# Second-layer FFN rewritten as seven block products per hidden tile (Winograd's 2×2 scheme), with its own weight pools and bank deal

A Trainium2 kernel in Tile, reviewed for correctness before it was run.

## The reference

~~~python
import jax, jax.numpy as jnp
from jax import lax
import numpy as np
D_MODEL = 1024
BATCH = 1
SEQ = 512
DEPTH = 2
GRID_W = 64
CTX_LEN = 256
N_HEADS = 16
HEAD_DIM = D_MODEL // N_HEADS
NA_ROWS = 8
NA_COLS = 16
CONV_WIDTH = 3
FFN_HIDDEN = -(-8 * D_MODEL // (3 * 256)) * 256
EPS = 1e-6
NEG_INF = -1e30
kernel_name = "hybrid_conv_natten_prefix_dit"
def _rms_norm(x, g):
    xf = x.astype(jnp.float32)
    y = xf * lax.rsqrt(jnp.mean(xf * xf, axis=-1, keepdims=True) + EPS)
    return (y * g.astype(jnp.float32)).astype(x.dtype)
def _modulate(h, shift, scale):
    return h * (1 + scale) + shift
def _swiglu(h, w_in, w_out):
    gate, up = jnp.split(h @ w_in, 2, axis=-1)
    return (jax.nn.silu(gate) * up) @ w_out
def _short_conv_mixer(h, w_in, conv_w, w_out):
    b_gate, c_gate, u = jnp.split(h @ w_in, 3, axis=-1)
    z = c_gate * u
    n = z.shape[1]
    pad = CONV_WIDTH // 2
    zp = jnp.pad(z, ((0, 0), (pad, pad), (0, 0)))
    zc = sum(conv_w[j] * zp[:, j:j + n] for j in range(CONV_WIDTH))
    return (b_gate * zc) @ w_out
def _qkv_heads(h, w_qkv, g_q, g_k):
    q, k, v = jnp.split(h @ w_qkv, 3, axis=-1)
    shp = h.shape[:-1] + (N_HEADS, HEAD_DIM)
    return _rms_norm(q.reshape(shp), g_q), _rms_norm(k.reshape(shp), g_k), v.reshape(shp)
def _neighbourhood_attention(h, hc, w_qkv, g_q, g_k, rpb, w_out, with_ctx_out):
    bsz, n, _ = h.shape
    rows = n // GRID_W
    kh = min(NA_ROWS, rows)
    scale = HEAD_DIM ** -0.5
    q, k, v = _qkv_heads(h, w_qkv, g_q, g_k)
    qc, kc, vc = _qkv_heads(hc, w_qkv, g_q, g_k)
    q_g = q.reshape(bsz, rows, GRID_W, N_HEADS, HEAD_DIM)
    k_g = k.reshape(bsz, rows, GRID_W, N_HEADS, HEAD_DIM)
    v_g = v.reshape(bsz, rows, GRID_W, N_HEADS, HEAD_DIM)
    col = jnp.arange(GRID_W)
    col_start = jnp.clip(col - NA_COLS // 2, 0, GRID_W - NA_COLS)
    col_ok = (col[None, :] >= col_start[:, None]) & (col[None, :] < col_start[:, None] + NA_COLS)
    dc = jnp.clip(col[None, :] - col[:, None] + NA_COLS - 1, 0, 2 * NA_COLS - 2)
    def row_block(r):
        r_start = jnp.clip(r - kh // 2, 0, rows - kh)
        q_r = lax.dynamic_index_in_dim(q_g, r, axis=1, keepdims=False)
        k_r = lax.dynamic_slice_in_dim(k_g, r_start, kh, axis=1)
        v_r = lax.dynamic_slice_in_dim(v_g, r_start, kh, axis=1)
        dr = r_start + jnp.arange(kh) - r + NA_ROWS - 1
        bias = rpb[:, dr][:, :, dc].astype(jnp.float32)
        bias = jnp.where(col_ok[None, None], bias, NEG_INF).transpose(0, 2, 1, 3)
        s_win = jnp.einsum('bqhd,brkhd->bhqrk', q_r, k_r,
                           preferred_element_type=jnp.float32) * scale + bias[None]
        s_ctx = jnp.einsum('bqhd,bchd->bhqc', q_r, kc,
                           preferred_element_type=jnp.float32) * scale
        s = jnp.concatenate([s_win.reshape(bsz, N_HEADS, GRID_W, kh * GRID_W), s_ctx], axis=-1)
        p = jax.nn.softmax(s, axis=-1).astype(v.dtype)
        p_win = p[..., :kh * GRID_W].reshape(bsz, N_HEADS, GRID_W, kh, GRID_W)
        p_ctx = p[..., kh * GRID_W:]
        return (jnp.einsum('bhqrk,brkhd->bqhd', p_win, v_r)
                + jnp.einsum('bhqc,bchd->bqhd', p_ctx, vc))
    o = lax.map(row_block, jnp.arange(rows))
    o = jnp.moveaxis(o, 0, 1).reshape(bsz, n, D_MODEL)
    y = o @ w_out
    if not with_ctx_out:
        return y, None
    sc = jnp.einsum('bqhd,bkhd->bhqk', qc, kc, preferred_element_type=jnp.float32) * scale
    pc = jax.nn.softmax(sc, axis=-1).astype(vc.dtype)
    oc = jnp.einsum('bhqk,bkhd->bqhd', pc, vc).reshape(bsz, hc.shape[1], D_MODEL)
    return y, oc @ w_out
def setup_inputs(seed: int = 0) -> dict:
    key = jax.random.key(seed)
    ks = jax.random.split(key, 18)
    D = D_MODEL
    n_conv = (DEPTH + 1) // 2
    n_attn = DEPTH // 2
    def nrm(k, shape):
        return jax.random.normal(k, shape, jnp.float32)
    def lin(k, shape, fan_in, gain=1.0):
        return nrm(k, shape) * (gain * fan_in ** -0.5)
    def norm_gain(k, shape):
        return 1.0 + 0.05 * nrm(k, shape)
    return {
        "x": nrm(ks[0], (BATCH, SEQ, D)),
        "c": nrm(ks[1], (BATCH, D)),
        "ctx": nrm(ks[2], (BATCH, CTX_LEN, D)),
        "c_ctx": nrm(ks[3], (D,)),
        "w_ada": lin(ks[4], (DEPTH, D, 6 * D), D, 0.5),
        "b_ada": 0.02 * nrm(ks[5], (DEPTH, 6 * D)),
        "norm_mix": norm_gain(ks[6], (DEPTH, D)),
        "norm_ffn": norm_gain(ks[7], (DEPTH, D)),
        "conv_w_in": lin(ks[8], (n_conv, D, 3 * D), D),
        "conv_w": lin(ks[9], (n_conv, CONV_WIDTH, D), CONV_WIDTH),
        "conv_w_out": lin(ks[10], (n_conv, D, D), D),
        "attn_w_qkv": lin(ks[11], (n_attn, D, 3 * D), D),
        "attn_q_norm": norm_gain(ks[12], (n_attn, HEAD_DIM)),
        "attn_k_norm": norm_gain(ks[13], (n_attn, HEAD_DIM)),
        "attn_rpb": 0.02 * nrm(ks[14], (n_attn, N_HEADS, 2 * NA_ROWS - 1, 2 * NA_COLS - 1)),
        "attn_w_out": lin(ks[15], (n_attn, D, D), D),
        "ffn_w_in": lin(ks[16], (DEPTH, D, 2 * FFN_HIDDEN), D),
        "ffn_w_out": lin(ks[17], (DEPTH, FFN_HIDDEN, D), FFN_HIDDEN),
    }
def reference(x, c, ctx, c_ctx, w_ada, b_ada, norm_mix, norm_ffn,
              conv_w_in, conv_w, conv_w_out,
              attn_w_qkv, attn_q_norm, attn_k_norm, attn_rpb, attn_w_out,
              ffn_w_in, ffn_w_out):
    for i in range(DEPTH):
        update_ctx = i < DEPTH - 1
        j = i // 2
        mod = jax.nn.silu(c) @ w_ada[i] + b_ada[i]
        mod_c = jax.nn.silu(c_ctx) @ w_ada[i] + b_ada[i]
        sh1, sc1, g1, sh2, sc2, g2 = jnp.split(mod[:, None, :], 6, axis=-1)
        sh1c, sc1c, g1c, sh2c, sc2c, g2c = jnp.split(mod_c, 6, axis=-1)
        h = _modulate(_rms_norm(x, norm_mix[i]), sh1, sc1)
        hc = _modulate(_rms_norm(ctx, norm_mix[i]), sh1c, sc1c)
        if i % 2 == 0:
            y = _short_conv_mixer(h, conv_w_in[j], conv_w[j], conv_w_out[j])
            yc = _short_conv_mixer(hc, conv_w_in[j], conv_w[j], conv_w_out[j]) if update_ctx else None
        else:
            y, yc = _neighbourhood_attention(h, hc, attn_w_qkv[j], attn_q_norm[j], attn_k_norm[j],
                                             attn_rpb[j], attn_w_out[j], update_ctx)
        x = x + g1 * y
        x = x + g2 * _swiglu(_modulate(_rms_norm(x, norm_ffn[i]), sh2, sc2), ffn_w_in[i], ffn_w_out[i])
        if update_ctx:
            ctx = ctx + g1c * yc
            ctx = ctx + g2c * _swiglu(_modulate(_rms_norm(ctx, norm_ffn[i]), sh2c, sc2c),
                                      ffn_w_in[i], ffn_w_out[i])
    return x
_drawn_inputs = setup_inputs
def setup_inputs(seed=0):
    import zlib
    import numpy as np
    out = dict(_drawn_inputs(seed))
    spreads = {}
    factors = {'ctx': 2.89, 'norm_ffn': 2.809, 'attn_q_norm': 8.0, 'attn_k_norm': 8.0, 'attn_rpb': 200.0}
    for name, (base, spread) in spreads.items():
        noise = np.random.default_rng([zlib.crc32(name.encode()), seed]).standard_normal(out[name].shape)
        drawn = base * np.exp(spread * noise) if base else spread * noise
        out[name] = __import__('jax').numpy.asarray(drawn.astype(out[name].dtype))
    for name, factor in factors.items():
        out[name] = (out[name] * factor).astype(out[name].dtype)
    return out
~~~

## The kernel before

This version passed the check below.

Parts that the change does not touch are left out, as marked.

~~~python
from contextlib import ExitStack, nullcontext
import numpy as np
import concourse.bass as bass
import concourse.tile as tile
from concourse import mybir
from concourse._compat import with_exitstack
F32 = mybir.dt.float32
F32R = mybir.dt.float32r
AF = mybir.ActivationFunctionType
ALU = mybir.AluOpType
AX = mybir.AxisListType
P = 128
D = 1024
KT = D // P
NX = 512
NC = 256
NH = 16
HD = 64
HID = 2816
HT = HID // P
EPS = 1e-6
BIG = 1e30
V_BADA, V_NMIX, V_NFFN, V_CONV, V_C, V_CC, V_QN, V_KN = 0, 96, 112, 128, 152, 160, 168, 169
V_N = 170
C_ID, C_IND, C_MASK = 0, 128, 160
MASK_AT = {0: (0, 192), 1: (192, 256), 2: (192, 256), 3: (448, 192)}
C_SEL = C_MASK + 640
C_N = C_SEL + 128
@with_exitstack
def dit_kernel(
    ctx: ExitStack,
    tc: tile.TileContext,
    xT: bass.AP,
    ctxT: bass.AP,
    vec: bass.AP,
    cst: bass.AP,
    w_ada: bass.AP,
    conv_w_in: bass.AP,
    conv_w_out: bass.AP,
    attn_w_qkv: bass.AP,
    rpb: bass.AP,
    attn_w_out: bass.AP,
    ffn_w_in: bass.AP,
    ffn_w_out: bass.AP,
    outT: bass.AP,
):
    nc = tc.nc
    const = ctx.enter_context(tc.tile_pool(name="const", bufs=1))
    xr = ctx.enter_context(tc.tile_pool(name="xr", bufs=1))
    hx = ctx.enter_context(tc.tile_pool(name="hx", bufs=1))
    wp = ctx.enter_context(tc.tile_pool(name="wp", bufs=3))
    nrm = ctx.enter_context(tc.tile_pool(name="nrm", bufs=2))
    psum = ctx.enter_context(tc.tile_pool(name="psum", bufs=1, space=bass.MemoryType.PSUM))
    rings, turn = {}, {}
    def deal(**uses):
        rings.clear()
        rings.update(uses)
    def bank(use, name):
        ring = rings[use]
        turn[use] = turn.get(use, -1) + 1
        return psum.tile([P, 512], F32, name=name, tag=f"b{ring[turn[use] % len(ring)]}")
    vt = const.tile([P, V_N], F32, name="vt")
    nc.sync.dma_start(out=vt, in_=vec)
    ct = const.tile([P, C_SEL], F32, name="ct")
    nc.scalar.dma_start(out=ct[:, :C_MASK], in_=cst[:, :C_MASK])
    ident = ct[:, C_ID:C_ID + P]
    ind = ct[:, C_IND:C_IND + 32]
    sel = const.tile([P, P], F32R, name="sel")
    sel_raw = nrm.tile([P, P], F32, name="sel_raw", tag="y", bufs=1)
    nc.scalar.dma_start(out=sel_raw, in_=cst[:, C_SEL:])
    nc.vector.tensor_copy(out=sel, in_=sel_raw)
    ones = const.tile([P, 32], F32, name="ones")
    nc.vector.memset(ones, 1.0)
    ones2 = const.tile([P, 2, 32], F32, name="ones2")
    nc.vector.memset(ones2, 0.0)
    nc.vector.memset(ones2[:, 0, 0:1], 1.0)
    nc.vector.memset(ones2[:, 1, 1:2], 1.0)
    eps = const.tile([P, 1], F32, name="eps")
    nc.vector.memset(eps, EPS)
    pick = const.tile([P, 4], F32, name="pick")
    nc.gpsimd.memset(pick, 0.0)
    for j in range(4):
        nc.gpsimd.memset(pick[32 * j:32 * j + 1, j:j + 1], 1.0)
    mod = [const.tile([P, 2, 48], F32, name=f"mod{i}") for i in range(2)]
    gains = {(0, 0): const.tile([P, 2, KT], F32, name="gain00")}
    x_t = [xr.tile([P, NX], F32, name=f"x{f}") for f in range(KT)]
    cc = [xr.tile([P, NX], F32, name=f"c{f}", tag=f"o{f}") for f in range(KT // 2)]
    c_t = [cc[f % 4][:, f // 4 * NC:(f // 4 + 1) * NC] for f in range(KT)]
    class Group:
        def __init__(self, key, tiles, cond, c0, n):
            self.key, self.cond, self.c0, self.n = key, cond, c0, n
            self.tiles = [t[:, c0:c0 + n] for t in tiles]
        def of(self, operand):
            return [[t[:, self.c0:self.c0 + self.n] for t in part] for part in operand]
    X, C = Group("x", x_t, 0, 0, NX), Group("c", c_t, 1, 0, NC)
    XA, XB = Group("x", x_t, 0, 0, NX // 2), Group("x", x_t, 0, NX // 2, NX // 2)
    FULL = {"x": X, "c": C}
    def in_order(inst):
        return tc.keep_in_program_order(inst)
    def load_set():
        return tc.keep_in_program_order(nc.scalar.add_instruction(mybir.InstLoadActFuncSet(
            name=nc.get_next_instruction_name(), engine=mybir.EngineType.Activation, act_func_set_id=6)))
    def behind(inst, prev):
        tc.add_manual_dep(inst, prev.name, mybir.DependencyInfo(
            mybir.DependencyClass.NoSync, mybir.DependencyReason.DATA), reason="order")
    def split(hi, lo, src, after=None, ordered=False):
        pinned = in_order if ordered else lambda m: m
        a = pinned(nc.scalar.copy(out=hi, in_=src))
        b = pinned(nc.vector.tensor_tensor(out=lo, in0=src, in1=hi.bitcast(F32), op=ALU.subtract))
        for m, prev in zip((a, b), after or ()):
            behind(m.ins, prev)
        return a.ins, b.ins
    hold = {}
    class Stream:
        def __init__(self, items, ahead=1):
            self.items, self.ahead, self.i, self.done, self.blocks = items, ahead, 0, [], {}
            self.hold = dict(hold)
            hold.clear()
        def _emit(self):
            key, half, src, nk, wide = self.items[len(self.done)]
            if key not in self.blocks:
                raw = wp.tile([P, 2048], F32, name="raw", tag="raw")
                raw_v = raw[:, :nk * wide].rearrange("p (k c) -> p k c", k=nk)
                nc.sync.dma_start(out=raw_v, in_=src)
                self.blocks = {k: v for k, v in self.blocks.items() if k[0] == key[0]}
                self.blocks[key] = raw_v
            s = self.blocks[key][:, :, half * P:(half + 1) * P]
            wh = wp.tile([P, 8 * P], F32R, name="wh", tag="wh")
            wl = wp.tile([P, 8 * P], F32R, name="wl", tag="wl")
            wh_v = wh[:, :nk * P].rearrange("p (k c) -> p k c", k=nk)
            wl_v = wl[:, :nk * P].rearrange("p (k c) -> p k c", k=nk)
            split(wh_v, wl_v, s, self.hold.get(len(self.done)))
            self.done.append([(wh_v[:, k, :], wl_v[:, k, :]) for k in range(nk)])
        def next(self):
            while len(self.done) < min(len(self.items), self.i + 1 + self.ahead):
                self._emit()
            w = self.done[self.i]
            self.done[self.i] = None
            self.i += 1
            return w
    def block(key, w, r0, nk, c0):
        src = w[r0:r0 + nk * P, c0:c0 + 256].rearrange("(k p) c -> p k c", p=P)
        return [(key, half, src, nk, 256) for half in range(2)]
    def single(key, w, r0, nk, c0):
        return [(key, 0, w[r0:r0 + nk * P, c0:c0 + P].rearrange("(k p) c -> p k c", p=P), nk, P)]
    def mm3_steps(outs, ws, hi, lo, step=0, first=True, last=True):
        nk = len(hi)
        for k in range(nk):
            for i, (part, src) in enumerate(((0, hi), (1, hi), (0, lo)) if len(outs) > 1 else ((0, hi), (0, lo), (1, hi))):
                for ps, w in zip(outs, ws):
                    m = nc.tensor.matmul(ps, w[k][part], src[k], start=(first and k == i == 0),
                                         stop=(last and k == nk - 1 and i == 2))
                    if mm3_steps.pin or mm3_steps.pin_all:
                        in_order(m)
                        mm3_steps.pin = False
                    if k == i == 0:
                        mm3_steps.begun.append(m.ins)
                    mm3_steps.last = m.ins
            if step and k % step == step - 1 and k < nk - 1:
                yield k
    mm3_steps.begun, mm3_steps.pin, mm3_steps.pin_all = [], False, False
    def mm3(outs, ws, hi, lo, hooks=None, first=True, last=True):
        mm3_steps.begun = []
        for k in mm3_steps(outs, ws, hi, lo, 1 if hooks else 0, first, last):
            if hooks and k in hooks:
                hooks[k]()
                mm3_steps.pin = True
    class Ada:
        def __init__(self, pool, cs):
            self.pool, self.cs = pool, cs
            self.steps = [(i, q, half) for i in range(2) for q in range(4 if i == 0 else 0, 12) for half in range(2)]
            self.pos, self.todo = 0, []
        def first_load(self, k0, n, part):
            nk = 8 // n
            raw = wp.tile([P, 2048], F32, name="raw", tag="raw")
            raw = raw.rearrange("p (k w c) -> p k w c", k=nk, w=2)
            for w in range(2):
                c0 = w * D + k0 * P
                in_order(nc.sync.dma_start(
                    out=raw[:, :, w, :], in_=w_ada[0, part * nk * P:(part + 1) * nk * P, c0:c0 + n * P].rearrange(
                        "(k p) c -> p k c", p=P)))
            return raw
        def first_sum(self, n, part, raw):
            nk, wd = 8 // n, n // 2 * P
            if part == 0:
                self.ps = bank("ada", "ada_ps")
            for j in range(4):
                for k in range(part * nk, part * nk + nk):
                    kk = k - part * nk
                    in_order(nc.tensor.matmul(
                        self.ps[32 * j:32 * j + 32, :wd], self.cs[:, k, :], raw[:, kk, j // 2, j % 2 * wd:(j % 2 + 1) * wd],
                        start=(k == 0), stop=(k == KT - 1)))
        def first_finish(self, k0, n):
            wd = n // 2 * P
            row = nrm.tile([P, 512], F32, name="row", tag="row", bufs=1)
            nc.scalar.copy(out=row[:, :wd], in_=self.ps[:, :wd])
            tp = bank("ada", "ada_tp")
            for s in range(n // 2):
                in_order(nc.tensor.transpose(out=tp[:, s * P:(s + 1) * P], in_=row[:, s * P:(s + 1) * P],
                                             identity=ident))
            tv = tp[:, :wd].rearrange("p (s w j m) -> p w j s m", s=n // 2, w=2, j=2)
            def cols(v):
                return v.rearrange("p (w k) -> p w k", w=2)[:, :, k0:k0 + n].rearrange("p w (j s) -> p w j s", j=2)
            for cond in range(2):
                nc.vector.tensor_tensor(out=cols(mod[0][:, cond, 0:16]), in0=tv[:, :, :, :, cond],
                                        in1=cols(vt[:, V_BADA:V_BADA + 16]), op=ALU.add)
                nc.vector.scalar_tensor_tensor(
                    out=gains[(0, 0)][:, cond, k0:k0 + n], in0=mod[0][:, cond, 8 + k0:8 + k0 + n], scalar=1.0,
                    in1=vt[:, V_NMIX + k0:V_NMIX + k0 + n], op0=ALU.add, op1=ALU.mult)
        def also(self):
            self.flush()
            self.step()
        def step(self, n=1):
            for _ in range(n):
                if self.pos < len(self.steps):
                    self._step(*self.steps[self.pos])
                    self.pos += 1
        def _step(self, i, q, half):
            raw = wp.tile([P, 2048], F32, name="raw", tag="raw")
            raw = raw.rearrange("p (k c) -> p k c", k=4)
            nc.sync.dma_start(out=raw, in_=w_ada[i, half * 512:(half + 1) * 512, q * 512:(q + 1) * 512].rearrange(
                "(k p) c -> p k c", p=P))
            both = i == 0 or q < 4
            if half == 0:
                self.flush()
                self.acc = [self.pool.tile([P, 512], F32, name=f"aa{c}", tag=f"aa{c}{q % 2}", bufs=1) for c in range(1 + both)]
            for kk in range(4):
                k = half * 4 + kk
                for c in range(1 + both):
                    w = self.cs[:, k, c:c + 1]
                    acc = self.acc[c]
                    if c == 0:
                        if k == 0:
                            nc.vector.tensor_scalar(out=acc, in0=raw[:, kk, :], scalar1=w, scalar2=None, op0=ALU.mult)
                        else:
                            nc.vector.scalar_tensor_tensor(out=acc, in0=raw[:, kk, :], scalar=w, in1=acc,
                                                           op0=ALU.mult, op1=ALU.add)
                    elif k == 0:
                        nc.scalar.activation(out=acc, in_=raw[:, kk, :], func=AF.Copy, scale=w)
                    else:
                        pr = nrm.tile([P, 512], F32, name="pr", tag="t")
                        nc.scalar.activation(out=pr, in_=raw[:, kk, :], func=AF.Copy, scale=w)
                        nc.gpsimd.tensor_tensor(out=acc, in0=acc, in1=pr, op=ALU.add)
            if half == 0:
                return
            self.todo.append((i, q, both, self.acc))
        def flush(self):
            if len(self.todo) < 2:
                return
            two, self.todo = self.todo, []
            i, q, both, _ = two[0]
            self.ps = bank("ada", "ada_ps")
            for c in range(1 + both):
                for j, (_, _, _, accs) in enumerate(two):
                    in_order(nc.tensor.matmul(self.ps[32 * j:32 * j + 32, :], ones2[:, c, :], accs[c],
                                              start=(c == 0), stop=(c == both)))
            self.finish(i, q // 2)
        def finish(self, i, g):
            row = nrm.tile([P, 512], F32, name="row", tag="row", bufs=1)
            nc.scalar.copy(out=row[0:64, :], in_=self.ps[0:64, :])
            tp = bank("ada", "ada_tp")
            for s in range(4):
                in_order(nc.tensor.transpose(out=tp[:, s * 64:(s + 1) * 64], in_=row[0:64, s * P:(s + 1) * P],
                                             identity=ident[0:64, 0:64]))
            tv = tp[:, 0:256].rearrange("p (s j m) -> p j s m", s=4, j=2)
            ba = vt[:, V_BADA + i * 48 + g * 8:V_BADA + i * 48 + g * 8 + 8].rearrange("p (j s) -> p j s", j=2)
            conds = range(2 if i == 0 or g < 2 else 1)
            for cond in conds:
                nc.vector.tensor_tensor(
                    out=mod[i][:, cond, g * 8:g * 8 + 8].rearrange("p (j s) -> p j s", j=2),
                    in0=tv[:, :, :, cond], in1=ba, op=ALU.add)
            if g not in (1, 4):
                return
            which = 0 if g == 1 else 1
            base = V_NMIX if which == 0 else V_NFFN
            gt = const.tile([P, 2, KT], F32, name=f"gain{i}{which}")
            for cond in conds:
                nc.vector.scalar_tensor_tensor(
                    out=gt[:, cond, :], in0=mod[i][:, cond, g * 8:g * 8 + 8], scalar=1.0,
                    in1=vt[:, base + i * KT:base + (i + 1) * KT], op0=ALU.add, op1=ALU.mult)
            gains[(i, which)] = gt
    def modv(i, cond, which, f):
        return mod[i][:, cond, which * 8 + f:which * 8 + f + 1]
    def newton(v, y):
        nc.vector.tensor_tensor(out=v, in0=v, in1=y, op=ALU.mult)
        nc.vector.scalar_tensor_tensor(out=v, in0=v, scalar=-0.5, in1=y, op0=ALU.mult, op1=ALU.mult)
        return nc.vector.scalar_tensor_tensor(out=y, in0=v, scalar=1.5, in1=y, op0=ALU.add, op1=ALU.mult)
    def rsqrt(v, y):
        nc.scalar.activation(out=y, in_=v, func=AF.Ln)
        nc.scalar.activation(out=y, in_=y, func=AF.Exp, scale=-0.5)
        newton(v, y)
    def operand(key):
        n = FULL[key].n
        return [[hx.tile([P, n], F32R, name=f"h{key}{part}{f}", tag=f"h{key}{part}{f}") for f in range(KT)]
                for part in "hl"]
    class Norm:
        def __init__(self, grp, i, which, slot, apart=1):
            self.grp, self.i, self.which, self.slot, self.apart, self.parts = grp, i, which, slot, apart, []
            self.a = nrm.tile([P, grp.n], F32, name=f"acc{slot}", tag=f"acc{slot}", bufs=1)
            self.bc, self.done = None, {}
        def square(self, f, eng):
# ... lines 302 to 308 left out
            sq = nrm.tile([P, NX], F32, name="sq", tag="sq")[:, :n]
# ... lines 310 to 317 left out
        def stats(self, use="mm", ordered=True, urgent=False):
            ch = self.grp.n // 4
            v = nrm.tile([P, P], F32, name="v", tag="v", bufs=1)[:, :ch]
            self.y = nrm.tile([P, P], F32, name="y", tag="y", bufs=1)[:, :ch]
            with tc.high_priority() if urgent else nullcontext():
# ... lines 323 to 333 left out
                self.ready = (e.ins, newton(v, self.y).ins)
        def spread(self, use="mm", ordered=True):
            ch = self.grp.n // 4
            self.bc = bank(use, "bc")
# ... lines 338 to 342 left out
        def apply(self, out, use="mm", ordered=True, urgent=False, tiles=range(KT)):
# ... lines 344 to 346 left out
            with tc.high_priority() if urgent else nullcontext():
# ... lines 348 to 350 left out
                for f in tiles:
                    t = nrm.tile([P, NX], F32, name="t", tag="t")[:, :n]
# ... lines 353 to 358 left out
                    self.done[f] = (a.ins, b.ins)
    def residual_tile(i, gate, f, grp, w, src, norm, hooks=None):
        hi, lo = grp.of(src)
        ps = bank("mm", "ps")[:, :grp.n]
        mm3([ps], [w], hi, lo, hooks)
        residual_add(i, gate, f, grp, ps, norm)
    def residual_add(i, gate, f, grp, ps, norm):
        nc.vector.scalar_tensor_tensor(out=grp.tiles[f], in0=ps, scalar=modv(i, grp.cond, gate, f),
                                       in1=grp.tiles[f], op0=ALU.mult, op1=ALU.add)
        if norm is not None:
            norm.square(f, nc.gpsimd)
    def residual(stream, i, gate, groups, srcs, norms=None, out=None, use="ada", along=None):
        tail = 2 if len(groups) == 2 and norms else 0
        ws = {}
# ... lines 373 to 387 left out
    def swiglu(tmp, ap_, i, groups, hs, chunks, ada=None, begin=None, norms=None, out=None, end=None, begin_norm=None):
# ... lines 389 to 400 left out
        def gate(g, pg, pu, srcs):
            n = groups[g].n
            sg = tmp.tile([P, NX], F32, name="sg", tag="ta")[:, :n]
            nc.scalar.activation(out=sg, in_=pg[:, :n], func=AF.Silu)
            nc.vector.tensor_tensor(out=sg, in0=pu[:, :n], in1=sg, op=ALU.mult)
            ah = ap_.tile([P, n], F32R, name=f"ah{g}", tag=f"ah{g}")
            al = ap_.tile([P, n], F32R, name=f"al{g}", tag=f"al{g}")
# ... lines 408 to 470 left out
    with ExitStack() as l0:
        tmp = l0.enter_context(tc.tile_pool(name="tmp0", bufs=2))
        ap0 = l0.enter_context(tc.tile_pool(name="ap0", bufs=8))
        cs = tmp.tile([P, KT, 32], F32, name="cs", bufs=1)
# ... lines 475 to 491 left out
        def conv(g, grp, f, pc, pu, pb):
            n, pad = grp.n, 8 if g == 0 else 1
            cg = tmp.tile([P, NX], F32, name="cg", tag="ta")[:, :n]
            nc.scalar.copy(out=cg, in_=pc)
            z = tmp.tile([P, NX + 16], F32, name="z", tag="tb")[:, :n + 2 * pad]
# ... lines 497 to 503 left out
            a = tmp.tile([P, NX], F32, name="a", tag="ta")[:, :n]
# ... lines 505 to 509 left out
            ah = ap0.tile([P, n], F32R, name=f"ah{g}", tag=f"ah{g}")
            al = ap0.tile([P, n], F32R, name=f"al{g}", tag=f"al{g}")
# ... lines 512 to 514 left out
        def first_weights(q, j):
            part = (1, 2, 0)[j]
            if q < 2:
                raw = wp.tile([P, 8 * P], F32, name="fraw", tag="wh" if q == 0 else "wl")
            elif j == 2:
                raw = tmp.tile([P, 512], F32, name="fraw", tag=f"aa{q - 2}0", bufs=1)
            elif q == 2:
                raw = tmp.tile([P, NX], F32, name="fraw", tag="ta")
            else:
                raw = tmp.tile([P, NX + 16], F32, name="fraw", tag="tb")
# ... lines 525 to 528 left out
            if q < 2:
                wh, wl = (ap0.tile([P, NX], F32R, name=nm, tag=nm) for nm in ("ah0", "al0"))
            else:
                if q == 2:
                    late[j] = [wp.tile([P, 8 * P], F32R, name=nm, tag=nm) for nm in ("wh", "wl")]
# ... lines 534 to 622 left out
    NK = NC + NX + 64
    with ExitStack() as l1:
        pa = l1.enter_context(tc.tile_pool(name="pa", bufs=2))
        po = l1.enter_context(tc.tile_pool(name="po", bufs=1))
# ... lines 627 to 629 left out
        sqc = nrm.tile([P, NX], F32, name="sqc", tag="acc0", bufs=1)
# ... lines 631 to 639 left out
        qls = [[pa.tile([P, NX], F32R, name=f"ql{t}{a}", tag=f"ql{t}{a}", bufs=1) for a in range(2)] for t in range(2)]
# ... lines 641 to 643 left out
        def project(pr, r):
            wq, wk, wv = st.next(), st.next(), st.next() if pr else None
            q_sb = pa.tile([P, NX], F32, name="q_sb", tag="q_sb", bufs=1)
            k_sb = pa.tile([P, NC + NX], F32, name="k_sb", tag="k_sb", bufs=1)
            v_sb = pa.tile([P, NC + NX], F32, name="v_sb", tag="v_sb", bufs=1)
            r.update(q_sb=q_sb, k_sb=k_sb, v_sb=v_sb, pr=pr)
            bias = pa.tile([P, 2, 256], F32, name="bias", tag="bias", bufs=1)
# ... lines 651 to 657 left out
            sq_q = nrm.tile([P, NX], F32, name="sq", tag="sq")
            sq_k = nrm.tile([P, NX], F32, name="sq", tag="sq")
# ... lines 660 to 686 left out
            v = nrm.tile([P, 512], F32, name="rv", tag="row", bufs=1)[0:96]
            nc.vector.tensor_scalar(out=v, in0=stt[0:96, :], scalar1=1.0 / HD, scalar2=EPS, op0=ALU.mult, op1=ALU.add)
            r["v"] = v
            if pr < KT - 1:
                nb = pa.tile([P, 2, 640], F32, name="nb", tag="nb", bufs=1)
                at = {(a, b): nb[:, a, MASK_AT[b][0]:sum(MASK_AT[b])] for a in range(2) for b in (0, 1, 3)}
            else:
                nb = [hx.tile([P, NX], F32, name=f"nb{t}", tag=f"hx{t}") for t in ("h6", "l6", "h7")]
# ... lines 695 to 703 left out
        def operands(r):
            q_sb, k_sb, v_sb, v = r["q_sb"], r["k_sb"], r["v_sb"], r["v"]
            y = nrm.tile([P, 512], F32, name="ry", tag="t")[0:96]
# ... lines 707 to 709 left out
            yh = nrm.tile([P, 512], F32R, name="yh", tag="row", bufs=1)[0:96]
            yl = nrm.tile([P, 512], F32R, name="yl", tag="t")[0:96]
            st.hold[5] = split(yh, yl, y)
            vv = pa.tile([P, 7, P], F32, name="vv", tag="vv")
            t1 = bank("mm", "t1")
            vx = v_sb[:, NC:]
            edge = nrm.tile([P, 192], F32, name="edge", tag="v", bufs=1)
# ... lines 717 to 734 left out
            qh = [pa.tile([P, NX], F32R, name=f"qh{a}", tag=f"qh{a}") for a in range(2)]
            ks = [pa.tile([P, NK], F32R, name=f"ks{a}", tag=f"ks{a}") for a in range(2)]
            ql = qls[r["pr"] % 2]
            nk = NC + NX
            for a in range(2):
                own, oth = slice(64 * a, 64 * a + 64), slice(64 - 64 * a, 128 - 64 * a)
                nc.scalar.copy(out=qh[a][own], in_=q_sb[own])
                nc.gpsimd.tensor_copy(out=qh[a][oth], in_=q_sb[own])
                nc.vector.tensor_tensor(out=ql[a][own], in0=q_sb[own], in1=qh[a][own].bitcast(F32), op=ALU.subtract)
                nc.scalar.copy(out=ks[a][own, :nk], in_=k_sb[own])
                nc.vector.tensor_tensor(out=ks[a][oth, :nk], in0=k_sb[own], in1=ks[a][own, :nk].bitcast(F32), op=ALU.subtract)
                nc.gpsimd.memset(ks[a][:, nk:].bitcast(F32), 0.0)
            r["ops"] = (qh, ql, ks, vv, r["nb"])
        TILES = {0: [(0, 5), (P, 6), (NC + 64, 0), (NC, 3)], 1: [(0, 5), (P, 6), (NC, 0), (NC + P, 1)],
                 2: [(0, 5), (P, 6), (NC, 1), (NC + P, 2)], 3: [(0, 5), (P, 6), (NC, 2), (NC + 64, 4)]}
        def keys(t, w0):
            return bass.AP(tensor=t.tensor, offset=t.offset, ap=[t.ap[0], [w0, 2], [1, 256]])
        def scores(r, b, a):
            qh, ql, ks, vv, nb = r["ops"]
            w0 = NC + max(0, P * b - 64)
            m0, ln = MASK_AT[b]
            tot = NC + ln
            bs = slice(b * P, (b + 1) * P)
            s = bank("s", "s")
            nc.tensor.matmul(s, qh[a][:, bs], keys(ks[a], w0), start=True, stop=False)
            nc.tensor.matmul(s, ql[a][:, bs], keys(ks[a], w0), start=False, stop=True)
            mn = pa.tile([P, 4], F32, name="mn", tag="mn", bufs=4)
            nc.vector.tensor_reduce(out=mn[:, 0:1], in_=s[:, 0:NC], op=ALU.min, axis=AX.X)
            nc.vector.tensor_tensor_reduce(out=s[:, NC:tot], in0=s[:, NC:tot], in1=nb[a, b],
                                           scale=1.0, scalar=mn[:, 0:1], op0=ALU.add, op1=ALU.min,
                                           accum_out=mn[:, 1:2])
            pt = pa.tile([P, 512], F32, name="pt", tag="pt")
            nc.scalar.activation(out=pt[:, :tot], in_=s[:, :tot], func=AF.Exp, scale=-1.0, bias=mn[:, 1:2],
                                 accum_out=mn[:, 2:3])
            nc.vector.reciprocal(out=mn[:, 3:4], in_=mn[:, 2:3])
            nc.vector.tensor_scalar(out=pt[:, :tot], in0=pt[:, :tot], scalar1=mn[:, 3:4], scalar2=None, op0=ALU.mult)
            return pt
        def turned(b, pt):
            tp = bank("tp", "tp")
            tps = pa.tile([P, 512], F32, name="tps", tag="tps")
            for j, (c0, vi) in enumerate(TILES[b]):
                nc.tensor.transpose(out=tp[:, j * P:(j + 1) * P], in_=pt[:, c0:c0 + P], identity=ident)
            nc.scalar.copy(out=tps, in_=tp)
            return tps
        def mean(r, b, tps, op_):
            vv = r["ops"][3]
            for j, (c0, vi) in enumerate(TILES[b]):
                for a in range(2):
                    own = slice(64 * a, 64 * a + 64)
                    in_order(nc.tensor.matmul(op_[own, 0:P], vv[:, vi, own], tps[a][:, j * P:(j + 1) * P],
                                              start=(j == 0), stop=(j == 3)))
# ... lines 786 to 789 left out
        def split_o(f, c0=0, c1=NX):
            if c0 == 0:
                for p, lst in enumerate(osrc):
                    if f < KT - 2:
                        lst.append(hx.tile([P, NX], F32R, name=f"hx{'hl'[p]}{f}", tag=f"hx{'hl'[p]}{f}"))
                    else:
                        tag, n = (("q_sb", NX), ("k_sb", NC + NX), ("v_sb", NC + NX), ("bias", NX))[2 * (f - KT + 2) + p]
                        lst.append(pa.tile([P, n], F32R, name=f"os{p}{f}", tag=tag, bufs=1)[:, :NX])
            split(osrc[0][f][:, c0:c1], osrc[1][f][:, c0:c1], o_t[f][:, c0:c1])
        last, norms = [], []
        def load_last():
            raw = wp.tile([P, 2048], F32, name="raw", tag="raw").rearrange("p (k c) -> p k c", k=2)
            nc.sync.dma_start(out=raw, in_=attn_w_out[0, (KT - 2) * P:KT * P, :].rearrange("(k p) c -> p k c", p=P))
            for k in range(2):
                for c in range(4):
                    hi, lo = (hx.tile([P, NC], F32R, name=f"hc{part}{4 * k + c}", tag=f"hc{part}{4 * k + c}")
                              for part in "hl")
                    split(hi, lo, raw[:, k, c * 256:(c + 1) * 256], ordered=True)
                    last.append((hi, lo))
                    yield
        def out_last(g, grp):
            for f in range(KT):
                w = [[t[:, f % 2 * P:(f % 2 + 1) * P] for t in last[4 * k + f // 2]] for k in range(2)]
                residual_tile(1, 2, f, grp, w, [part[KT - 2:] for part in osrc], norms[g])
                yield
        def out_first():
            for f in range(KT):
                ps = bank("mm", "ps")
                yield from mm3_steps([ps], [st.next()], osrc[0][:KT - 2], osrc[1][:KT - 2], 2)
                residual_add(1, 2, f, X, ps, None)
                yield None
        r, nxt = {}, {}
        drain(project(0, r))
        o_t += [(xr if f < 4 else po).tile([P, NX], F32, name=f"o{f}", tag=f"o{f}") for f in range(KT)]
        first, prj = operands(r), project(1, nxt)
        for g in [first, prj, first, prj, prj, first]:
            next(g, None)
        drain(prj)
        def run(units, side, pace):
            pts, pos = {}, 0
            for u in range(len(units) + 1):
                if u < len(units):
                    pts[u] = [scores(pairs[units[u][0]], units[u][1], a) for a in range(2)]
                if u > 0:
                    pr, b = units[u - 1]
                    tps = [turned(b, pt) for pt in pts.pop(u - 1)]
                    if pos < len(side):
                        next(side[pos], None)
                        pos += 1
                    op_ = bank("op", "op")
                    mean(pairs[pr], b, tps, op_)
                    nc.vector.tensor_copy(out=o_t[pr][:, b * P:(b + 1) * P], in_=op_[:, 0:P])
                    if pr >= KT - 2 and b % 2 == 1:
                        split_o(pr, (b - 1) * P, (b + 1) * P)
                while pos < min(pace(2 * u + 1), len(side)):
                    next(side[pos], None)
                    pos += 1
            for g in side[pos:]:
                next(g, None)
        pairs = {0: r, 1: nxt}
        for pr in range(KT - 2):
            pairs[pr + 2] = {}
            ops, prj = operands(pairs[pr + 1]), project(pr + 2, pairs[pr + 2])
            run([(pr, b) for b in range(4)], [ops, prj, ops, prj, prj, ops] + [prj] * 17,
                lambda u: 2 * (u + 1) + u // 2)
            del pairs[pr]
        for f in range(KT - 2):
            split_o(f)
        norms += [Norm(XA, 1, 1, 0, 2), Norm(XB, 1, 1, 1, 2)]
        hs, held = [], []
        def after_a():
            yield from out_last(0, XA)
            norms[0].stats()
            yield
            norms[0].spread()
            held.append(rings["mm"][turn["mm"] % 3])
            yield
            hs.append(operand("x"))
            for f in range(KT):
                norms[0].apply(hs[0], tiles=[f])
                yield
        ops, outs, ld, nxt = operands(pairs[KT - 1]), out_first(), load_last(), after_a()
        run([(pr, 2 * h + b) for h in range(2) for pr in (KT - 2, KT - 1) for b in range(2)],
            [ops, outs, ops, outs, outs, ops] + [outs] * 5 + [ld, outs, outs] * 8 + [nxt] * 19, lambda u: 5 * (u + 1) // 2 + u // 2)
        deal(mm=[b for b in range(8) if b not in held])
        drain(out_last(1, XB))
    with ExitStack() as l2:
        tmp = l2.enter_context(tc.tile_pool(name="tmp2", bufs=3))
        ap2 = l2.enter_context(tc.tile_pool(name="ap2", bufs=10))
        nB = norms[1]
        swiglu(tmp, ap2, 1, [X], hs, (8, 8, 6),
               begin=[(0, XA, {3: nB.stats, 6: lambda: nB.apply(hs[0])}, None), (0, XB, None, None)])
        for f in range(KT):
            nc.scalar.dma_start(out=outT[f * P:(f + 1) * P, :], in_=x_t[f])
def _const_table():
    t = np.zeros((P, C_N), np.float32)
    t[:, C_ID:C_ID + P] = np.eye(P)
    t[0:64, C_IND] = 1.0
    t[64:128, C_IND + 1] = 1.0
    for g in range(3):
        t[32 * g, C_SEL:C_SEL + 64] = 1.0
        t[32 * g + 1, C_SEL + 64:C_SEL + 128] = 1.0
    qc = np.arange(P) // 8
    for b, (m0, ln) in MASK_AT.items():
        kc = np.arange(ln) // 8 + max(0, 16 * b - 8)
        start = np.clip(qc + 16 * b - 8, 0, 48)[:, None]
        ok = (kc[None] >= start) & (kc[None] < start + 16)
        t[:, C_MASK + m0:C_MASK + m0 + ln] = np.where(ok, 0.0, BIG)
    return t
def _feat(a):
    return a.reshape(-1, P).T
def kernel(x, c, ctx, c_ctx, w_ada, b_ada, norm_mix, norm_ffn, conv_w_in, conv_w, conv_w_out,
           attn_w_qkv, attn_q_norm, attn_k_norm, attn_rpb, attn_w_out, ffn_w_in, ffn_w_out):
    import concourse.bacc as _bacc
    import concourse.tile as _tile
    from concourse.bass_utils import run_bass_kernel_spmd as _run
    f = np.asarray
    xT = f(x)[0].reshape(8, 64, D).transpose(2, 1, 0).reshape(D, NX)
    vec = np.concatenate([
        _feat(f(b_ada)), _feat(f(norm_mix)), _feat(f(norm_ffn)), _feat(f(conv_w)), _feat(f(c)), _feat(f(c_ctx)),
        np.tile(f(attn_q_norm)[0], 2)[:, None], np.tile(f(attn_k_norm)[0], 2)[:, None]], axis=1)
    p, k = np.arange(P), np.arange(256)
    dr = (k % 8)[None] - (p % 8)[:, None] + 7
    dc = np.clip((k // 8)[None] - 8 - (p // 8)[:, None] + 15, 0, 30)
    rp = f(attn_rpb)[0][:, dr, dc]
    ins = dict(xT=xT, ctxT=f(ctx)[0].T, vec=vec, cst=_const_table(), w_ada=f(w_ada), conv_w_in=f(conv_w_in),
               conv_w_out=f(conv_w_out), attn_w_qkv=f(attn_w_qkv), rpb=rp, attn_w_out=f(attn_w_out),
               ffn_w_in=f(ffn_w_in), ffn_w_out=f(ffn_w_out))
    nc = _bacc.Bacc("TRN2", target_bir_lowering=False, num_devices=1)
    arrays, args = {}, []
    for name, a in ins.items():
        a = np.ascontiguousarray(a)
        arrays[f"in_{name}_dram"] = a
        args.append(nc.dram_tensor(f"in_{name}_dram", a.shape, mybir.dt.from_np(a.dtype), kind="ExternalInput").ap())
    args.append(nc.dram_tensor("out_0_dram", (D, NX), F32, kind="ExternalOutput").ap())
    with _tile.TileContext(nc, schedule_with_timeline_sim=True) as tc:
        dit_kernel(tc, *args)
    r = _run(nc, [arrays], core_ids=[0])
    o = r.results[0]["out_0_dram"]
    return np.ascontiguousarray(o.reshape(D, 64, 8).transpose(2, 1, 0).reshape(1, NX, D))
~~~

## The change

The last FFN's input projection is treated as a 2×2 block product: gate and up rows, two halves of the contraction, two halves of the tokens. Winograd's form then needs seven products where eight were used. Sums of weight blocks are made on GpSimd, and sums of activation blocks are made once in `second_half`. Partial products share PSUM banks by accumulating after an intermediate copy. The old weight pool is closed early to make room, and four hidden tiles start on the first token half while the second half's norm is still being finished.

~~~diff
--- before.py
+++ after.py
@@ -47,11 +47,12 @@
     nc = tc.nc
     const = ctx.enter_context(tc.tile_pool(name="const", bufs=1))
     xr = ctx.enter_context(tc.tile_pool(name="xr", bufs=1))
     hx = ctx.enter_context(tc.tile_pool(name="hx", bufs=1))
-    wp = ctx.enter_context(tc.tile_pool(name="wp", bufs=3))
     nrm = ctx.enter_context(tc.tile_pool(name="nrm", bufs=2))
     psum = ctx.enter_context(tc.tile_pool(name="psum", bufs=1, space=bass.MemoryType.PSUM))
+    early = ctx.enter_context(ExitStack())
+    wp = early.enter_context(tc.tile_pool(name="wp", bufs=3))
     rings, turn = {}, {}
     def deal(**uses):
         rings.clear()
         rings.update(uses)
@@ -148,18 +149,19 @@
         for k in range(nk):
             for i, (part, src) in enumerate(((0, hi), (1, hi), (0, lo)) if len(outs) > 1 else ((0, hi), (0, lo), (1, hi))):
                 for ps, w in zip(outs, ws):
                     m = nc.tensor.matmul(ps, w[k][part], src[k], start=(first and k == i == 0),
-                                         stop=(last and k == nk - 1 and i == 2))
+                                         stop=(last and k == nk - 1 and i == 2),
+                                         skip_group_check=mm3_steps.more)
                     if mm3_steps.pin or mm3_steps.pin_all:
                         in_order(m)
                         mm3_steps.pin = False
                     if k == i == 0:
                         mm3_steps.begun.append(m.ins)
                     mm3_steps.last = m.ins
             if step and k % step == step - 1 and k < nk - 1:
                 yield k
-    mm3_steps.begun, mm3_steps.pin, mm3_steps.pin_all = [], False, False
+    mm3_steps.begun, mm3_steps.pin, mm3_steps.pin_all, mm3_steps.more = [], False, False, False
     def mm3(outs, ws, hi, lo, hooks=None, first=True, last=True):
         mm3_steps.begun = []
         for k in mm3_steps(outs, ws, hi, lo, 1 if hooks else 0, first, last):
             if hooks and k in hooks:
@@ -872,14 +874,189 @@
         run([(pr, 2 * h + b) for h in range(2) for pr in (KT - 2, KT - 1) for b in range(2)],
             [ops, outs, ops, outs, outs, ops] + [outs] * 5 + [ld, outs, outs] * 8 + [nxt] * 19, lambda u: 5 * (u + 1) // 2 + u // 2)
         deal(mm=[b for b in range(8) if b not in held])
         drain(out_last(1, XB))
+    early.close()
     with ExitStack() as l2:
-        tmp = l2.enter_context(tc.tile_pool(name="tmp2", bufs=3))
-        ap2 = l2.enter_context(tc.tile_pool(name="ap2", bufs=10))
+        wf = l2.enter_context(tc.tile_pool(name="wf", bufs=6))
+        sp = l2.enter_context(tc.tile_pool(name="sp", bufs=1))
+        ap2 = l2.enter_context(tc.tile_pool(name="ap2", bufs=8))
+        tmp = l2.enter_context(tc.tile_pool(name="tmp2", bufs=2))
+        HN = NX // 2
         nB = norms[1]
-        swiglu(tmp, ap2, 1, [X], hs, (8, 8, 6),
-               begin=[(0, XA, {3: nB.stats, 6: lambda: nB.apply(hs[0])}, None), (0, XB, None, None)])
+        xh, xl = hs[0]
+        t4 = [[sp.tile([P, HN], F32R, name=f"t4{part}{k}", tag=f"t4{part}{k}") for k in range(4)] for part in "hl"]
+        hc = [[hx.tile([P, NC], F32R, name=f"hc{part}{k}", tag=f"hc{part}{k}") for k in range(KT)] for part in "hl"]
+        lo_, hi_ = slice(0, HN), slice(HN, NX)
+        bop = {1: [[t[:, lo_] for t in part[:4]] for part in (xh, xl)],
+               2: [[t[:, lo_] for t in part[4:]] for part in (xh, xl)],
+               3: [[t[:, hi_] for t in part[4:]] for part in (xh, xl)],
+               4: t4,
+               5: [[t[:, hi_] for t in part[:4]] for part in (xh, xl)],
+               6: [part[:4] for part in hc],
+               7: [part[4:] for part in hc]}
+        def second_half():
+            i, which, bc = nB.i, nB.which, nB.bc
+            keep = []
+            with tc.high_priority():
+                for k in range(4):
+                    h = ap2.tile([P, NX], F32, name="hb", tag="ah")
+                    for kk, cols in ((k, lo_), (k + 4, hi_)):
+                        t = nrm.tile([P, NX], F32, name="t", tag="t")[:, :HN]
+                        nc.vector.scalar_tensor_tensor(out=t, in0=XB.tiles[kk], scalar=gains[(i, which)][:, 0, kk:kk + 1],
+                                                       in1=bc[:, :HN], op0=ALU.mult, op1=ALU.mult)
+                        nc.scalar.activation(out=h[:, cols], in_=t, func=AF.Identity, bias=modv(i, 0, 3 * which, kk))
+                    tt = ap2.tile([P, NX], F32, name="tt", tag="al")
+                    t1, t2 = tt[:, lo_], tt[:, hi_]
+                    nc.vector.tensor_tensor(out=t1, in0=h[:, lo_], in1=bop[1][0][k].bitcast(F32), op=ALU.subtract)
+                    nc.vector.tensor_tensor(out=t1, in0=t1, in1=bop[1][1][k].bitcast(F32), op=ALU.subtract)
+                    nc.vector.tensor_tensor(out=t2, in0=h[:, hi_], in1=t1, op=ALU.subtract)
+                    split(bop[6][0][k], bop[6][1][k], t2)
+                    keep.append((h, t1, t2))
+                for k in range(4):
+                    split(bop[5][0][k], bop[5][1][k], keep[k][1])
+                for k in range(4):
+                    h, t1, t2 = keep[k]
+                    uu = ap2.tile([P, NX], F32, name="uu", tag="al" if k % 2 else "ah")
+                    t3, t4_ = uu[:, lo_], uu[:, hi_]
+                    nc.gpsimd.tensor_tensor(out=t3, in0=h[:, hi_], in1=h[:, lo_], op=ALU.subtract)
+                    split(bop[7][0][k], bop[7][1][k], t3)
+                    split(bop[3][0][k], bop[3][1][k], h[:, hi_])
+                    nc.gpsimd.tensor_tensor(out=t4_, in0=bop[2][0][k].bitcast(F32), in1=t2, op=ALU.subtract)
+                    nc.gpsimd.tensor_tensor(out=t4_, in0=t4_, in1=bop[2][1][k].bitcast(F32), op=ALU.add)
+                    split(bop[4][0][k], bop[4][1][k], t4_)
+        chunks, ahead, begun = (8, 8, 6), 3, 4
+        todo = [(j, 1) for j in range(2)] + ["stats", (0, 2), (2, 1), "spread", (1, 2), (3, 1), (2, 2), (3, 2), "second"]
+        first, t0 = set(range(begun)), 0
+        for ci, n_t in enumerate(chunks):
+            for j in range(t0, t0 + n_t):
+                todo += [(j, p) for p in (1, 6, 5, 2, 7, 3, 4) if j not in first or p not in (1, 2)]
+            todo += [("out", ci, f) for f in range(KT)]
+            t0 += n_t
+        starts = [sum(chunks[:ci]) for ci in range(len(chunks))]
+        pieces = []
+        for it in todo:
+            if isinstance(it, str):
+                continue
+            if it[0] == "out":
+                _, ci, f = it
+                for k0 in range(0, chunks[ci], 4):
+                    pieces.append(("t", (ci, f // 2, k0), f % 2, min(4, chunks[ci] - k0)))
+            else:
+                pieces.append(("p",) + it)
+        raws, sums, done, at = {}, {}, [], [0]
+        def load(key):
+            if key in raws:
+                return raws[key]
+            raw = wf.tile([P, 1024], F32, name="raw", tag="raw")
+            if key[0] == "m":
+                raw = raw.rearrange("p (k c) -> p k c", k=KT)
+                c0 = key[2] * HID + key[1] * P
+                nc.sync.dma_start(out=raw, in_=ffn_w_in[1, :, c0:c0 + P].rearrange("(k p) c -> p k c", p=P))
+            else:
+                ci, fp, k0 = key
+                n, r0 = min(4, chunks[ci] - k0), (starts[ci] + k0) * P
+                raw = raw[:, :n * 256].rearrange("p (k c) -> p k c", k=n)
+                nc.sync.dma_start(out=raw, in_=ffn_w_out[1, r0:r0 + n * P, fp * 256:(fp + 1) * 256].rearrange(
+                    "(k p) c -> p k c", p=P))
+            raws[key] = raw
+            return raw
+        def summed(j):
+            if j not in sums:
+                m1, m2 = load(("m", j, 0)), load(("m", j, 1))
+                s1, s2, s3, s4 = (sp.tile([P, 4, P], F32, name=f"s{n}", tag=f"s{n}") for n in range(1, 5))
+                nc.gpsimd.tensor_tensor(out=s1, in0=m2[:, 0:4], in1=m2[:, 4:8], op=ALU.add)
+                nc.gpsimd.tensor_tensor(out=s2, in0=s1, in1=m1[:, 0:4], op=ALU.subtract)
+                nc.gpsimd.tensor_tensor(out=s3, in0=m1[:, 0:4], in1=m2[:, 0:4], op=ALU.subtract)
+                nc.gpsimd.tensor_tensor(out=s4, in0=m1[:, 4:8], in1=s2, op=ALU.subtract)
+                sums[j] = {5: s1, 6: s2, 7: s3, 3: s4}
+            return sums[j]
+        def emit():
+            it = pieces[len(done)]
+            if it[0] == "t":
+                _, key, half, n = it
+                src = load(key)[:, :, half * P:(half + 1) * P]
+            else:
+                _, j, p = it
+                n = 4
+                if p in (1, 2):
+                    src = load(("m", j, 0))[:, 4 * p - 4:4 * p]
+                elif p == 4:
+                    src = load(("m", j, 1))[:, 4:8]
+                else:
+                    src = summed(j)[p]
+            wh = wf.tile([P, 4, P], F32R, name="wh", tag="wh")
+            wl = wf.tile([P, 4, P], F32R, name="wl", tag="wl")
+            split(wh[:, :n], wl[:, :n], src)
+            done.append([(wh[:, k, :], wl[:, k, :]) for k in range(n)])
+        def piece():
+            while len(done) < min(len(pieces), at[0] + 1 + ahead):
+                emit()
+            at[0] += 1
+            w, done[at[0] - 1] = done[at[0] - 1], None
+            return w
+        pair, srcs = {}, ([], [])
+        def product(j, p):
+            d = pair.setdefault(j, {})
+            use = {1: "a", 2: "a", 5: "c", 3: "c", 6: "b", 7: "b", 4: "b"}[p]
+            if p in (1, 5, 6):
+                d[use] = bank(use, f"ps_{use}")[:, :HN]
+            ps = d[use]
+            w = piece()
+            mm3_steps.pin = True
+            more = p not in (1, 5, 6)
+            mm3_steps.more = more
+            mm3([ps], [w], *bop[p], None, not more, True)
+            mm3_steps.more = False
+            if p == 1:
+                d["s1"] = tmp.tile([P, HN], F32, name="s1", tag="s1", bufs=begun)
+                nc.scalar.copy(out=d["s1"], in_=ps)
+            elif p == 2:
+                d["sg"] = tmp.tile([P, NX], F32, name="sg", tag="sg", bufs=begun)
+                nc.scalar.activation(out=d["sg"][:, lo_], in_=ps, func=AF.Silu)
+            elif p == 6:
+                d["u2"] = tmp.tile([P, HN], F32, name="u2", tag="u2")
+                nc.vector.tensor_tensor(out=d["u2"], in0=ps, in1=d["s1"], op=ALU.add)
+            elif p == 5:
+                d["s5"] = tmp.tile([P, HN], F32, name="s5", tag="s5")
+                nc.scalar.copy(out=d["s5"], in_=ps)
+            elif p == 7:
+                d["up"] = xr.tile([P, NX], F32, name="up", tag=f"o{j % 2}")
+                u3 = tmp.tile([P, HN], F32, name="u3", tag="u3")
+                nc.vector.tensor_tensor(out=u3, in0=ps, in1=d["s1"], op=ALU.add)
+                nc.gpsimd.tensor_tensor(out=d["up"][:, hi_], in0=u3, in1=d["s5"], op=ALU.add)
+            elif p == 3:
+                g2 = d["sg"][:, hi_]
+                nc.vector.tensor_tensor(out=g2, in0=ps, in1=d["u2"], op=ALU.add)
+                nc.scalar.activation(out=g2, in_=g2, func=AF.Silu)
+            else:
+                nc.vector.tensor_tensor(out=d["up"][:, lo_], in0=ps, in1=d["s1"], op=ALU.add)
+                nc.vector.tensor_tensor(out=d["sg"], in0=d["up"], in1=d["sg"], op=ALU.mult)
+                ah = ap2.tile([P, NX], F32R, name="ah", tag="ah")
+                al = ap2.tile([P, NX], F32R, name="al", tag="al")
+                split(ah, al, d["sg"])
+                srcs[0].append(ah)
+                srcs[1].append(al)
+                del pair[j]
+        deal(a=[0, 1], b=[2, 3], c=[4, 5], mm=[6, 7])
+        for it in todo:
+            if it == "stats":
+                nB.stats()
+            elif it == "spread":
+                nB.spread()
+            elif it == "second":
+                second_half()
+            elif it[0] == "out":
+                _, ci, f = it
+                w = [x for k0 in range(0, chunks[ci], 4) for x in piece()]
+                ps = bank("mm", "ps")
+                mm3_steps.pin = True
+                mm3([ps], [w], *srcs)
+                residual_add(1, 5, f, X, ps, None)
+                if f == KT - 1:
+                    srcs = ([], [])
+            else:
+                product(*it)
         for f in range(KT):
             nc.scalar.dma_start(out=outT[f * P:(f + 1) * P, :], in_=x_t[f])
 def _const_table():
     t = np.zeros((P, C_N), np.float32)
~~~

## The check

The check is the build for the chip, then a run in the instruction-level simulator with its race detector on. The run must end, and the outputs must be finite and agree with the reference within bounds. The ways it can end:

A. it passes
B. a data race: two accesses to the same memory (SBUF, PSUM or DRAM) that nothing orders, a PSUM bank conflict among them
C. a semaphore race: a wait that different increments can meet, or an increment or clear that is not ordered with a wait and can change what the wait sees
D. deadlock or hang: instructions wait on each other for ever, whether the build finds the cycle, the simulator stops, or the run times out
E. NaN or inf turns up in an output or on the way
F. wrong values: finite, but they differ from the reference by more than the check allows
G. a read of memory that was never written or still holds another tile's data, or an access out of bounds
H. the build refuses the kernel: no space, an operand or instruction that the hardware rules do not allow, or a check of the builder such as low-precision accumulation
I. the chip stops the program with an error

## The review, before the run

**Algebra.** Let A11, A12 be the gate blocks, A21, A22 the up blocks, and B the activation blocks.
- `summed` gives S1=A21+A22, S2=S1−A11, S3=A11−A21, S4=A12−S2.
- `second_half` gives T1=B12−B11, T2=B22−T1, T3=B22−B12. Its `t4_` is B21−T2, the negative of the usual T4, so product 4 is added rather than subtracted.
- Bank a holds P1+P2, which is gate low.
- `u2` is P6+P1. Bank c, P5+P3, plus `u2` is gate high.
- Bank b, P6+P7, plus `s1` plus `s5` is up high. Bank b after P4, plus `s1`, is up low.

All four outputs match. Piece keys match the products: `4 * p - 4:4 * p` for 1 and 2, `m2[4:8]` for 4, `{5: s1, 6: s2, 7: s3, 3: s4}` for the rest.

**Reopened PSUM groups.** This place deserves the least trust. P2, P7, P4 and P3 run with `first=False` after a group that ended with `stop=True`, under `skip_group_check`. The Trainium skill, "PSUM — Partial Sum Buffer", says stop has no effect on the written bits and a matmul without start adds where they are set. P1, P5 and P6 start the bank and set the bits on the same 256 columns and 128 partitions. No other group starts in that bank before its last product. The copies to `s1`, `s5` and `u2` read the same columns that the next product writes, so Tile orders them.

**Banks.** `deal(a=[0, 1], b=[2, 3], c=[4, 5], mm=[6, 7])` is disjoint.
- Bank a with four tiles begun: (0,1), (1,1), (0,2), then (2,1) reuses tile 0's bank after its last product. (1,2) precedes (3,1).
- `bc` stays in an mm bank until `second_half`. The first output tile comes later.

**Slots, in program order.**
- `raw`, 6 slots: four gate loads, then up 0 and up 1. Gate 0 is free after `summed(0)`, before a seventh load.
- `wh`/`wl`, 6 slots: at most five pieces are outstanding, because an output takes two pieces with `ahead` 3.
- Each of `s1`..`s4` in `sp`, 1 slot: the splits for 6, 5, 7 and 3 of tile j are emitted before `summed(j+1)`.
- `s1` and `sg` in `tmp`, 4 slots: tile 4 starts after tile 0 has finished.
- `ah`/`al`, 8 slots: six temporaries each, all dead after `second_half`. A chunk then keeps at most 8, freed by its outputs.
- `up` in tags `o0`, `o1`: their attention tiles were split earlier.

Pinned first matmuls follow this same order, so no cycle appears.

**Space.** The new layer-2 pools take 49152 + 16384 + 32768 + 18432 = 116736 bytes per partition. The attention phase's `wp` (49152), the visible `pa` tags (60416 plus `mn`) and `po` (8192) total at least 117760 over the same outer pools, and that version built. `wp` is now the last outer pool and closes after `l1`, so pool nesting holds. Nothing uses it later.

**Writes before reads.**
- `up` high is written at 7 and low at 4. `sg` low is written at 2 and high at 3. The multiply comes at 4.
- T1 replaces B12 in the high columns of tiles 0–3. B12 itself lives on in `hb`, so T3 is still correct.
- The `hc` tags wait for `out_last(1, XB)`.
- `x_t` is not updated by an output until `second_half` has read it.

**Shapes and engines.**
- Chunks 8+8+6=22. The two-block remainder uses `:n` throughout.
- GpSimd operands are all SBUF. Each VectorE add has one PSUM input.
- Matmul operands are written as F32R.
- `srcs` is rebound in the enclosing scope, so `product` sees the new lists.
- The omitted `spread` must put its result in `bc[:, :256]`. The four chunks of 64 make that likely.

**Numerics.** The three-pass split is kept. Winograd's sums enlarge rounding by a small factor, and this stage comes after the sharp softmax, so nothing amplifies the error.

Chances: A 82%, B 2%, C 1%, D 4%, E 1%, F 4%, G 2%, H 4%, I 0%.

Forecast: A

## The result

The version passed the check. It also gave the right result on a Trainium2 chip.

## An earlier try

An earlier version of this change was refused by the build:

~~~text
ValueError: Not enough space for pool "tmp2" with 22 kb per partition, max_allocated=0 in MemoryType.SB. There was 19.84375 kb per partition left
  Pool allocated at kernel.py:882
  line 1099, in kernel: dit_kernel(tc, *args)
~~~

From that version to this one:

~~~diff
--- before.py
+++ after.py
@@ -144,28 +144,29 @@
         return [(key, half, src, nk, 256) for half in range(2)]
     def single(key, w, r0, nk, c0):
         return [(key, 0, w[r0:r0 + nk * P, c0:c0 + P].rearrange("(k p) c -> p k c", p=P), nk, P)]
     def mm3_steps(outs, ws, hi, lo, step=0, first=True, last=True):
         nk = len(hi)
         for k in range(nk):
             for i, (part, src) in enumerate(((0, hi), (1, hi), (0, lo)) if len(outs) > 1 else ((0, hi), (0, lo), (1, hi))):
                 for ps, w in zip(outs, ws):
                     m = nc.tensor.matmul(ps, w[k][part], src[k], start=(first and k == i == 0),
-                                         stop=(last and k == nk - 1 and i == 2))
+                                         stop=(last and k == nk - 1 and i == 2),
+                                         skip_group_check=mm3_steps.more)
                     if mm3_steps.pin or mm3_steps.pin_all:
                         in_order(m)
                         mm3_steps.pin = False
                     if k == i == 0:
                         mm3_steps.begun.append(m.ins)
                     mm3_steps.last = m.ins
             if step and k % step == step - 1 and k < nk - 1:
                 yield k
-    mm3_steps.begun, mm3_steps.pin, mm3_steps.pin_all = [], False, False
+    mm3_steps.begun, mm3_steps.pin, mm3_steps.pin_all, mm3_steps.more = [], False, False, False
     def mm3(outs, ws, hi, lo, hooks=None, first=True, last=True):
         mm3_steps.begun = []
         for k in mm3_steps(outs, ws, hi, lo, 1 if hooks else 0, first, last):
             if hooks and k in hooks:
                 hooks[k]()
                 mm3_steps.pin = True
     class Ada:
         def __init__(self, pool, cs):
             self.pool, self.cs = pool, cs
@@ -996,33 +997,36 @@
         pair, srcs = {}, ([], [])
         def product(j, p):
             d = pair.setdefault(j, {})
             use = {1: "a", 2: "a", 5: "c", 3: "c", 6: "b", 7: "b", 4: "b"}[p]
             if p in (1, 5, 6):
                 d[use] = bank(use, f"ps_{use}")[:, :HN]
             ps = d[use]
             w = piece()
             mm3_steps.pin = True
-            mm3([ps], [w], *bop[p], None, p in (1, 5, 6), p in (2, 3, 4))
+            more = p not in (1, 5, 6)
+            mm3_steps.more = more
+            mm3([ps], [w], *bop[p], None, not more, True)
+            mm3_steps.more = False
             if p == 1:
                 d["s1"] = tmp.tile([P, HN], F32, name="s1", tag="s1", bufs=begun)
                 nc.scalar.copy(out=d["s1"], in_=ps)
             elif p == 2:
                 d["sg"] = tmp.tile([P, NX], F32, name="sg", tag="sg", bufs=begun)
                 nc.scalar.activation(out=d["sg"][:, lo_], in_=ps, func=AF.Silu)
             elif p == 6:
                 d["u2"] = tmp.tile([P, HN], F32, name="u2", tag="u2")
                 nc.vector.tensor_tensor(out=d["u2"], in0=ps, in1=d["s1"], op=ALU.add)
             elif p == 5:
                 d["s5"] = tmp.tile([P, HN], F32, name="s5", tag="s5")
                 nc.scalar.copy(out=d["s5"], in_=ps)
             elif p == 7:
-                d["up"] = tmp.tile([P, NX], F32, name="up", tag="up")
+                d["up"] = xr.tile([P, NX], F32, name="up", tag=f"o{j % 2}")
                 u3 = tmp.tile([P, HN], F32, name="u3", tag="u3")
                 nc.vector.tensor_tensor(out=u3, in0=ps, in1=d["s1"], op=ALU.add)
                 nc.gpsimd.tensor_tensor(out=d["up"][:, hi_], in0=u3, in1=d["s5"], op=ALU.add)
             elif p == 3:
                 g2 = d["sg"][:, hi_]
                 nc.vector.tensor_tensor(out=g2, in0=ps, in1=d["u2"], op=ALU.add)
                 nc.scalar.activation(out=g2, in_=g2, func=AF.Silu)
             else:
                 nc.vector.tensor_tensor(out=d["up"][:, lo_], in0=ps, in1=d["s1"], op=ALU.add)
~~~

## Which parts matter

Each of these was run through the same check:

- the change without its part at lines 876 to 881 (from `with ExitStack() as l2:`) of the kernel before: passed the check

## Why

**Space decides the earlier failure.** The refused version asked for 22 kb in `tmp2` with 19.84375 kb left. Two bufs of `up` at 2 kB made 4 kB of that. Moving `up` to `xr.tile([P, NX], F32, name="up", tag=f"o{j % 2}")` leaves `s1` 4, `sg` 8, `u2` 2, `s5` 2 and `u3` 2, which is 18 kB. It fits with about 1.8 kB to spare. The new home takes no extra space, because tags `o0` and `o1` already exist in `xr` at [P, NX]. Their attention tiles are dead after `split_o`. The new `hc` tiles likewise reuse tags that `load_last` already allocates at [P, NC].

**Reopened accumulation.** P1, P5 and P6 start a bank. P2, P7, P4 and P3 use `first=False` on the same 256 columns and all 128 partitions, with `skip_group_check=mm3_steps.more`. The Trainium skill, "PSUM — Partial Sum Buffer", says stop leaves the written bits alone and that a matmul without start adds where they are set. No other group starts in that bank until its last product. If P7 also started, P6 would be overwritten and both up halves would be wrong but finite (not run).

**Reads between products.** `u2` must see P6 alone, `u3` P6+P7, and `s1` P1 alone. Each read is traced before the next product writes the same columns, and Tile orders the two. Had P7 been placed before the `u2` add, gate high would contain P7 (not run).

**Signs.** `t4_` is B21−T2, so product 4 is added. Keeping T2−B21 with the same addition would spoil up low (not run).

**T1 in place of B12.** `split(bop[5][0][k], ...)` puts T1 in the high columns of tiles 0–3, where the old body put B12. The new body keeps B12 in `hb`, which T3 reads afterwards.

**Slots.** An output tile takes two pieces. At its second `piece()` call there are `ahead + 2` = 5 pieces outstanding, against six `wh`/`wl` slots. With `ahead` at 5 there would be seven. The seventh split would stand in code before the matmul that frees the first slot, so it would have to wait until the scheduler brings that matmul forward (not run). Each of `s1`..`s4` has one slot, and the splits for products 6, 5, 7 and 3 of a tile are emitted before `summed(j+1)`.

**Early start.** Bank a has two banks for four begun tiles. The order (0,1), (1,1), (0,2), (2,1), (1,2), (3,1) closes each bank before its reuse. `s1` and `sg` have `bufs=begun`, four slots, and in the code tile 4 starts after the last product of tiles 0–3.

**Closing `wp`.** It is the last outer SBUF pool and `early.close()` comes after `l1` ends. All later weights come from `wf`.

**What is not settled.** The fix also changed the group flags. The earlier version left P1, P5, P6 and P7 without a stop, and it stopped at the space check, so no run shows whether that alone would have been accepted. The run without the new layer-2 body passed, which shows that the other edits are harmless beside the old body. It does not test the seven products. The run shown does not say whether `early.close()` was still present in it. The bodies of `stats` and `spread` are left out above.

## On a chip

The main open point is whether real PSUM keeps adding after a group has been stopped and read, with `skip_group_check` set on those matmuls. The skill page on PSUM reports measurements on trn2 that support it, and this version did give the right result on a Trainium2 chip. Nothing shown covers other inputs.

## The review in hindsight

The forecast was right. Three steps decided it: the full Winograd expansion with the flipped sign of `t4_`, the argument that reopened groups find their bits set, and the space comparison of 116736 bytes against at least 117760 in the attention phase.

The space comparison was the valuable one, because an earlier try failed exactly there. The build message puts the room for the four layer-2 pools at 96 + 19.84 kb, about 115.8, against 114 used. The margin is real but thin, and the review reached the right side of it by a lower bound without knowing the limit.

One small gap is real. It accepted `skip_group_check` by its name and argued only from the hardware bits, not from whether the builder and simulator accept a matmul that adds to a closed group. The pass closes that.

## What to carry to other kernels

When a kernel phase is rewritten with its own pools, total the bytes of every tag times its bufs and compare with a phase that already built over the same outer pools. A tile moved to a dead tag of equal size in an outer pool takes no extra space, but it gets that tag's number of slots and must wait for the tag's earlier tiles; here it removed 4 kB from the pool that was refused, and the version with it (and with changed group flags) passed. When partial sums are added up on the same columns and partitions of a PSUM bank, check that one matmul starts them, that later ones cover the same columns and partitions without start, and that each intermediate read stands between the right two products.
